# A change to a kernel

A Trainium2 kernel in raw Bass. Each change is traced through the code before it is run; then its result is given, and at the end why.

## The inputs

From the reference program:

~~~python
D_MODEL = 1024
BATCH = 1
SEQ = 512
DEPTH = 2
GLA_HEADS = 4
GLA_DK = 64
GLA_DV = 128
GLA_RANK = 16
GLA_TAU = 16.0
GLA_CHUNK = 64
DIFF_HEADS = 4
DIFF_DH = 64
DIFF_DV = 2 * DIFF_DH
Q_BLOCK = 128
A_QK = GLA_HEADS * GLA_DK
A_V = GLA_HEADS * GLA_DV
B_QK = DIFF_HEADS * 2 * DIFF_DH
B_V = DIFF_HEADS * DIFF_DV
EVEN_IN = 2 * A_QK + 2 * A_V + GLA_RANK + 2 * B_QK + B_V
EVEN_MIX = A_V + B_V
DIL_PATTERNS = ((128, 1), (512, 4), (2048, 16))
DIL_GROUPS = 3
DIL_HEADS = 4
DIL_DH = 128
ODD_IN = DIL_GROUPS * 3 * DIL_HEADS * DIL_DH
ODD_MIX = DIL_HEADS * DIL_DH
D_FF = 2816
CONV_W = 3
EPS = 1e-6
N_EVEN = (DEPTH + 1) // 2
N_ODD = DEPTH // 2
GRID_W = 64
CTX_LEN = 256
HEAD_DIM = 64
ATTN_WIDTH = D_MODEL // 2
N_Q_HEADS = ATTN_WIDTH // HEAD_DIM
N_KV_HEADS = 2
Q_GROUP = N_Q_HEADS // N_KV_HEADS
KV_WIDTH = N_KV_HEADS * HEAD_DIM
ATTN_SCALE = HEAD_DIM ** -0.5
ROPE_THETA = 10000.0
POOL_WINDOWS = (2, 4, 8, 16)
POOL_WIDTH = D_MODEL - ATTN_WIDTH
CHUNK = 128
N_MOD = 9
def setup_inputs(seed=0):
    out = dict(first_inputs(seed))
    for name, value in second_inputs(seed + 1).items():
        if name != "x":
            out[name + "_2"] = value
    return out
def setup_inputs(seed=0):
    import zlib
    import numpy as np
    out = dict(_drawn_inputs(seed))
    spreads = {}
    factors = {'norm_ffn': 2.999,
     'ev_b_a': 2.961,
     'ev_gla_gain': 6.311,
     'ev_dq_gain': 4.566,
     'ev_dk_gain': 4.969,
     'ev_lq1': 6.184,
     'ev_lk1': 8.0,
     'ev_diff_gain': 4.793,
     'od_q_gain': 8.0,
     'od_k_gain': 8.0,
     'ffn_conv_b': 6.192,
     'ctx_2': 8.0,
     'c_ctx_2': 4.253,
     'b_mod_2': 5.589,
     'norm_g_2': 3.245,
     'qk_norm_g_2': 8.0,
     'pool_scale_2': 8.0,
     'v_norm_g_2': 21.575,
     'b_sp_2': 31.081,
     'ev_lq2': 8.0,
     'ev_lk2': 8.0}
    for name, (base, spread) in spreads.items():
        noise = np.random.default_rng([zlib.crc32(name.encode()), seed]).standard_normal(out[name].shape)
        drawn = base * np.exp(spread * noise) if base else spread * noise
        out[name] = __import__('jax').numpy.asarray(drawn.astype(out[name].dtype))
    for name, factor in factors.items():
        out[name] = (out[name] * factor).astype(out[name].dtype)
    return out
~~~

## The kernel

This version passes the check below. Parts that the changes do not touch are left out, as marked.

~~~python
from contextlib import ExitStack
import numpy as np
import concourse.bass as bass
from concourse import mybir
F32 = mybir.dt.float32
F32R = mybir.dt.float32r
U32 = mybir.dt.uint32
ALU = mybir.AluOpType
ACT = mybir.ActivationFunctionType
AX_X = mybir.AxisListType.X
P = 128
D = 1024
DC = D // P
S = 512
TT = S // P
CTX = 256
FF = 2816
FC = FF // P
SLAB = 2048
# ... lines 20 to 37 left out
HALVED = {"cffn0": ("even_out", 0, "conv0"), "mix1": ("conv0", 30, "odd_in0"), "cffn1": ("odd_out", 0, "conv1"),
          "m01": ("ffn00", 30, "a_in"), "m02": ("a_out", 0, "ffn01"), "m10": ("ffn01", 30, "ffn10"),
          "m11": ("ffn10", 30, "c_in"), "m12": ("c_out", 0, "ffn11")}
EXTRA = {}
for _name, (_last, _i, _next) in HALVED.items():
    assert PLAN[_next][0] == PLAN[_last][0] + _i + 4
# ... lines 44 to 54 stand in the diff
    SQ_AT[_name], SUM_AT[_name], STAT_AT[_name] = _a, _b, _c
    _a, _b, _c = _a + len(SUMS[_name]), _b + len(SUMS[_name]) - 1, _c + (2 if _name in HALVED else 1)
HALVED_ROUNDS = {NORM_ROUND[n] for n in HALVED}
HALVED_AT = {NORM_ROUND[n]: HALVED[n][:2] for n in HALVED}
# ... lines 59 to 65 left out
def written(r, c, first_half=False):
    return ROUND[r] + c + 1 + (4 if r in HALVED_ROUNDS and c >= 4 and not first_half else 0)
# ... lines 68 to 74 stand in the diff
    _n += _k
PC = {}
_n = 0
for _name, _k in [("eps", 1), ("norm_mix", 16), ("norm_ffn", 16), ("conv_w", 2 * 3 * 2 * FC), ("conv_b", 2 * 2 * FC),
# ... lines 79 to 90 left out
SM_MAX, SM_SUM = 8, 12
# ... lines 92 to 98 left out
def build(nc, stream, mod_stream, c_rows, params, xT, ctxT, keep, k_even, k_odd, k_a, w_a2, pool_w, w_spT, b_sp, out):
    def ts(i, n):
        return bass.ts(i, n)
    with ExitStack() as es:
        def sb(name, shape, dt=F32):
            return es.enter_context(nc.sbuf_tensor(name, shape, dt))
        def sem(name):
            return es.enter_context(nc.semaphore(name))
        x = sb("x", [P, DC, S])
        h_hi = sb("h_hi", [P, DC, S], F32R)
        h_lo = sb("h_lo", [P, DC, S], F32R)
# ... lines 110 to 115 left out
        rstd = sb("rstd", [P, 2, S])
# ... lines 117 to 124 left out
        crow = sb("crow", [P, 2, D])
# ... lines 126 to 130 left out
        def scope(tensors):
            made = []
            with ExitStack() as own:
# ... lines 134 to 145 stand in the diff
            ("aq", [P, 2, S]), ("ak", [P, 2, S]), ("sag", [P, 4, S]), ("bq", [P, 4, S]), ("bk", [P, 4, S]),
            ("av", [P, TT, S]), ("bv", [P, TT, S]), ("arT", [16, S]), ("wa2", [16, 256]), ("ke", [P, NEVEN]),
# ... lines 148 to 158 left out
        _, hc_hi, hc_lo = scope([("below_hc", [P, 26 * S + 224]), ("hc_hi", [P, DC, CTX], F32R),
                                 ("hc_lo", [P, DC, CTX], F32R)])
        u, vt, wsp, bsp, sv, vss = scope([
# ... lines 162 to 169 left out
        whi_done = sem("whi_done")
        wlo_done = sem("wlo_done")
        wlo_pool_done = sem("wlo_pool_done")
        slab_done = sem("slab_done")
        half_done = sem("half_done")
        stg_ready = sem("stg_ready")
# ... lines 176 to 182 stand in the diff
        sum_done = sem("sum_done")
# ... lines 184 to 189 stand in the diff
        act_step = sem("act_step")
        pool_step = sem("pool_step")
# ... lines 192 to 194 left out
        ctx_loaded = sem("ctx_loaded")
        mod_loaded = [sem("mod_loaded0"), sem("mod_loaded1")]
        mod_col = sem("mod_col")
        crow_loaded = sem("crow_loaded")
# ... lines 199 to 202 left out
        def att_sems(n):
            return {k: sem(f"{n}_{k}") for k in ("scores", "negmax", "probs", "weights", "turned", "copied", "mixed",
                                                 "taken")}
        def hn_sems(n):
            return {k: sem(f"{n}_{k}") for k in ("sq", "stat", "rstd", "out")}
# ... lines 208 to 219 left out
        cmix = {k: sem(f"cmix_{k}") for k in ("ss", "rs", "v", "mixed", "sv")}
        DIFF_U = [(hd, t) for hd in range(4) for t in range(TT)]
        ODD_U = [(hh, r) for hh in range(2) for r in range(4)]
        A_U = [(hd, t) for hd in range(8) for t in range(TT)]
        def slab_of(name, i=0):
            return PLAN[name][0] + i
# ... lines 226 to 232 stand in the diff
            return xhi[:, EXTRA[s]] if s in EXTRA else whi[:, s % 2]
        def w_lo(s):
            return xlo[:, EXTRA[s]] if s in EXTRA else wlo[:, s % 2]
        nf, nmx = PC["norm_ffn"], PC["norm_mix"]
        PLAIN = {"mix0": nmx, "cffn0": nf, "mix1": nmx + 8, "cffn1": nf + 8}
        ADAPTED = {"ctx0": (0, 0, 1), "ctx1": (1, 24, 1), "m00": (2, 0, 0), "m01": (3, 24, 0), "m02": (4, 48, 0),
                   "m10": (5, 72, 0), "m11": (6, 96, 0), "m12": (7, 120, 0)}
        def norm_scale(norm, c):
            if norm in PLAIN:
                return par[:, PLAIN[norm] + c:PLAIN[norm] + c + 1]
            return modA[:, ADAPTED[norm][0], c:c + 1]
        def norm_shift(norm, c):
            if norm in PLAIN:
                return None
            _, k, w = ADAPTED[norm]
            return modT[:, k + c, w:w + 1]
        def projections_taken(e, name):
            end = PLAN[name][0] + PLAN[name][1]
            e.wait_ge(whi_done, end + 2)
            e.wait_ge(wlo_done, end + 2)
# ... lines 253 to 259 stand in the diff
                sp.wait_ge(wlo_done, s - 1)
                sp.wait_ge(wlo_pool_done, s - 1)
                sp.dma_start(raw[:, slot, :], at).then_inc(raw_loaded[slot], 16)
# ... lines 263 to 271 left out
            sp.wait_ge(stg_ready, SPLIT["conv1"][0] + 1)
            sp.dma_start(cx[:], ctxT.rearrange("(c p) t -> p c t", p=P)).then_inc(ctx_loaded, 16)
            loads(first, NSLAB)
            for c in range(DC):
                sp.wait_ge(x_written, written(("ffn11", 2), c))
                sp.dma_start(out[c * P:(c + 1) * P, :], x[:, c, :]).then_inc(stored, 16)
            sp.wait_ge(stored, 16 * DC)
        @block.tensor
        def _(pe):
            mm = nc.tensor.matmul
            def slab_split(s):
                pe.wait_ge(whi_done, s + 1)
                pe.wait_ge(wlo_done, s + 1)
                pe.wait_ge(wlo_pool_done, s + 1)
# ... lines 286 to 291 left out
            def half_out(s, kc, K, js, a_hi, a_lo, at):
                h, lo = w_hi(s), w_lo(s)
                for j in js:
                    w = slice(kc * 256 + j * P, kc * 256 + (j + 1) * P)
                    last = three(acc[s % 2][j][:, at:at + HS], h[:, w], lo[:, w], a_hi[:, kc, at:at + HS],
                                 a_lo[:, kc, at:at + HS], kc == 0, kc == K - 1)
                return last
            def unit_ready(norm, u):
                pe.wait_ge(hi_done, SPLIT[norm][0] + u + 1)
                pe.wait_ge(lo_done, SPLIT[norm][0] + u + 1)
            def stat(norm, k):
                cnt = len(SUMS[norm]) - 1
                a, b = (0, TOKENS[norm]) if norm not in HALVED else (k * HS, k * HS + HS)
                pe.wait_ge(sum_done, SUM_AT[norm] + (7 if norm in HALVED and k == 0 else cnt))
                if STAT_AT[norm]:
                    pe.wait_ge(rstd_ready, STAT_AT[norm])
                mm(aux[0][:, a:b], mean_of[D], ss[:, a:b], start=True, stop=True).then_inc(stat_done, 1)
# ... lines 309 to 314 stand in the diff
                    unit_ready(norm, kc)
                    for i in range(2):
                        half_out(n0 + i, kc, DC, js[i], h_hi, h_lo, 0)
                    if norm in HALVED and kc == 4:
                        stat(norm, 1)
                for i in range(2):
# ... lines 321 to 324 left out
                    last.then_inc(slab_done, 1)
# ... lines 326 to 345 left out
            def slab_out(s, slot, a_hi, a_lo, K, T, js=(0, 1), split0=None):
                slab_split(s)
                for kc in range(K):
                    if split0 is not None:
                        pe.wait_ge(hi_done, split0 + kc + 1)
                        pe.wait_ge(lo_done, split0 + kc + 1)
                    for j in js:
                        o = acc[slot][j][:, 0:T]
                        hi, lo = w_tile(whi, slot, kc, j), w_tile(wlo, slot, kc, j)
                        mm(o, hi, a_hi[:, kc, 0:T], start=(kc == 0), stop=False)
                        mm(o, hi, a_lo[:, kc, 0:T], start=False, stop=False)
                        last = mm(o, lo, a_hi[:, kc, 0:T], start=False, stop=(kc == K - 1))
                last.then_inc(slab_done, 1)
            def slab_tokens(s, slot, tiles, col0=0, ncol=256):
                slab_split(s)
                for i, tok in enumerate(tiles):
                    o = acc[slot][i // 2][:, 256 * (i % 2):256 * (i % 2) + ncol]
                    for kc in range(DC):
                        w_h = whi[:, slot, kc * 256 + col0:kc * 256 + col0 + ncol]
                        w_l = wlo[:, slot, kc * 256 + col0:kc * 256 + col0 + ncol]
                        a_h, a_l = h_hi[:, kc, tok], h_lo[:, kc, tok]
                        mm(o, a_h, w_h, start=(kc == 0), stop=False)
                        mm(o, a_l, w_h, start=False, stop=False)
                        last = mm(o, a_h, w_l, start=False, stop=(kc == DC - 1))
                last.then_inc(slab_done, 1)
            def slabs(s0, n, a_hi, a_lo, K, T, split0=None):
                peel = min(2, n) if split0 is not None else 0
                for i in range(peel):
                    slab_out(s0 + i, (s0 + i) % 2, a_hi, a_lo, K, T, split0=split0 if i == 0 else None)
                if (n - peel) // 2 > 1:
                    with pe.Fori(0, (n - peel) // 2) as i:
                        for j in range(2):
                            s = s0 + peel + j
                            slab_out(s + 2 * i, s % 2, a_hi, a_lo, K, T)
                    rest = s0 + peel + (n - peel) // 2 * 2
                else:
# ... lines 382 to 388 stand in the diff
                if middle:
                    stat(middle, 0)
                slabs(s + 2, 6, h_hi, h_lo, DC, T)
                slabs(s + 8, 8, h_hi, h_lo, DC, T)
# ... lines 393 to 402 stand in the diff
                for i in tiles:
                    n = HN[name][0] + i
                    pe.wait_ge(hn["sq"], n + 1)
                    mm(aux[n % 2][:, 0:T], mean_of[width], sq[:, n % 2, 0:T], start=True, stop=True)\
                        .then_inc(hn["stat"], 1)
# ... lines 408 to 444 left out
            toks = [slice(t * P, (t + 1) * P) for t in range(TT)]
# ... lines 446 to 523 left out
            for ps in range(2):
# ... lines 525 to 551 left out
                        last = mm(o, v, oWT[:, n % 2, b * P:(b + 1) * P], start=(b == 0), stop=(b == 5))
                    return last
# ... lines 554 to 564 stand in the diff
            head_stats("a", [0, 1], 64)
            slot = (s + 2) % 2
            slab_split(s + 2)
# ... lines 568 to 579 left out
            last.then_inc(slab_done, 1)
            pe.wait_ge(stage_loaded, 80)
# ... lines 582 to 636 left out
            pe.wait_ge(stg_ready, SPLIT["a"][0] + 8)
            halved("m02", h_hi, h_lo, DC, SPLIT["a"][0])
            ffn("ffn01", S, lead=2)
            last_halved("ffn01", "m10")
# ... lines 641 to 650 stand in the diff
                if g >= 2:
                    pe.wait_ge(cmix["sv"], g - 1)
                for t in range(TT):
                    last = mm(aux[2 + g % 2][:, t * P:(t + 1) * P], vt[:, t, g * P:(g + 1) * P], wsp[:, g, :],
                              start=True, stop=True)
                last.then_inc(cmix["mixed"], 1)
# ... lines 657 to 660 left out
        def _(act):
# ... lines 662 to 667 left out
            def split_next(s, i2=0):
                if s + 2 < NSLAB:
                    act.wait_ge(raw_loaded[s % 2], 16 * ((s + 2) // 2 + 1) + 8 * i2)
                    act.wait_ge(slab_done, s + 1 + i2)
                    A(whi[:, s % 2, :], raw[:, s % 2, :], ACT.Copy).then_inc(whi_done, 1)
            def square(norm, k):
                c, a, b = SUMS[norm][k]
                x_ready(act, norm, c, first_half=(a == 0 and b == HS and norm in HALVED))
                if k == 0:
                    if STAT_AT[norm]:
                        act.wait_ge(stat_done, STAT_AT[norm])
                    dst = ss[:, a:b]
                else:
                    if k >= 3:
                        act.wait_ge(sum_done, SUM_AT[norm] + k - 2)
                    dst = sq[:, k % 2, a:b]
                A(dst, res[TOKENS[norm]][:, c, a:b], ACT.Square).then_inc(sq_ready, 1)
            def split_extra(s):
                act.wait_ge(raw_loaded[s % 2], 16 * (s // 2 + 1))
                A(w_hi(s), raw[:, s % 2, :], ACT.Copy).then_inc(whi_done, 1)
# ... lines 688 to 694 left out
            def inverse(name, k=0):
                a, b = (0, TOKENS[name]) if name not in HALVED else (k * HS, k * HS + HS)
                act.wait_ge(stat_done, STAT_AT[name] + k + 1)
                if hn_count[0]:
                    act.wait_ge(hn["out"], hn_count[0])
                r = rstd[:, RSTD_SLOT[name], a:b]
                inv_rms(aux[0][:, a:b], r, r).then_inc(rstd_ready, 1)
            def unit_hi(norm, u):
                c, a, b = UNITS[norm][u]
                n = SPLIT[norm][0] + u
                act.wait_ge(stg_ready, n + 1)
                shift = norm_shift(norm, c)
                if shift is None:
                    A(h_hi[:, c, a:b], stgh[:, u % 4, :], ACT.Copy).then_inc(hi_done, 1)
                else:
                    A(h_hi[:, c, a:b], stgh[:, u % 4, :], ACT.Identity, bias=shift).then_inc(hi_done, 1)
            def halved(norm, then=None):
                s0 = slab_of(*HALVED[norm][:2])
                for i in range(2):
# ... lines 714 to 724 stand in the diff
                for u in range(4):
                    unit_hi(norm, u)
                square(norm, 10)
# ... lines 728 to 739 left out
            def head_square(n, src, T=S):
                if n >= 2:
                    act.wait_ge(hn["stat"], n - 1)
                A(sq[:, n % 2, 0:T], src, ACT.Square).then_inc(hn["sq"], 1)
            def head_inverse(n, T=S):
                act.wait_ge(hn["stat"], n + 1)
# ... lines 746 to 749 left out
            def head_step(name, i, s, srcs):
# ... lines 751 to 754 left out
                act.wait_ge(whi_done, s + 3)
# ... lines 756 to 770 left out
            def mod_load(m, used, i2, per):
                act.wait_ge(mod_col, used + 2 * i2)
                if isinstance(i2, int):
                    src = mod_stream[m]
# ... lines 775 to 781 stand in the diff
                    g, v = acc[slot][0][:, 0:T], acc[slot][1][:, 0:T]
# ... lines 783 to 786 left out
                    act.wait_ge(slab_done, s + 1 + i2)
                    if kind == "conv":
                        wc = PC["conv_w"] + layer * 3 * 2 * FC
                        bc = PC["conv_b"] + layer * 2 * FC
                        act.wait_ge(stg_ready, n - 1 + i2)
                        A(cg[:, b, 0:T], g, ACT.Identity, scale=par[:, bass.ds(wc + 2 * 2 * FC + c + i2, 1)],
                          bias=par[:, bass.ds(bc + c + i2, 1)]).then_inc(center_done, 1)
                        A(cv[:, b, 0:T], v, ACT.Identity, scale=par[:, bass.ds(wc + 2 * 2 * FC + FC + c + i2, 1)],
                          bias=par[:, bass.ds(bc + FC + c + i2, 1)]).then_inc(center_done, 1)
                    else:
                        act.wait_ge(stg_ready, n - 1 + i2)
                        A(sg[:, b, 0:T], g, ACT.Silu).then_inc(silu_done, 1)
# ... lines 799 to 801 left out
                    if kind == "conv":
                        act.wait_ge(tap_done, 4 * (CONV_CH[name] + c) + 2 + 4 * i2)
                        A(sg[:, b, 0:T], cg[:, b, 0:T], ACT.Silu).then_inc(silu_done, 1)
# ... lines 805 to 808 left out
                def up(s, c0, cnt, slot_mid, between=None):
# ... lines 810 to 815 left out
                    with act.Fori(0, (cnt - tail) // 2 - 1) as i:
                        for j in range(2):
                            chunk(s + 2 + j, (s + j) % 2, c0 + 2 + j, 2 * i, n0 + c0 + 2 + j,
                                  mid_hi[:, slot_mid, bass.ds(2 * i + 2 + j, 1), 0:T])
                    for j in range(cnt - tail, cnt):
# ... lines 821 to 839 stand in the diff
                    if n >= n0 + 2:
                        act.wait_ge(sems["weights"], n - 1)
                    b = n % 2
                    for c in range(ncomp):
                        w = width(n)
                        last = A(p_ap[:, b, c * S:c * S + w], flat[b][:, c * S:c * S + w], ACT.Exp, scale=scale,
                                 bias=small[:, SM_MAX + 2 * b + c:SM_MAX + 2 * b + c + 1],
# ... lines 847 to 859 left out
            def take(name, i, dst, w=S):
                s = slab_of(name, i)
                act.wait_ge(slab_done, s + 1)
                if dst is not None:
                    A(dst, acc[s % 2][0][0:dst.shape[0], 0:w], ACT.Copy)
# ... lines 865 to 873 stand in the diff
            for b in range(2):
                act.wait_ge(raw_loaded[b], 16)
                A(whi[:, b, :], raw[:, b, :], ACT.Copy).then_inc(whi_done, 1)
            load_ln_exp()
# ... lines 878 to 883 stand in the diff
            for i in range(2):
                s = slab_of("even_in", 3 + i)
                act.wait_ge(slab_done, s + 1)
# ... lines 887 to 889 left out
            act.wait_ge(crow_loaded, 16)
            A(crow[:], crow[:], ACT.Silu).then_inc(crow_ready, 1)
# ... lines 892 to 897 left out
            def gla_pair(p):
# ... lines 899 to 903 left out
                A(kk[:, p, :], gt[:, 1, :], ACT.Ln, bias=ones[:, 0:1]).then_inc(gla["abs"], 1)
# ... lines 905 to 939 left out
            act.wait_ge(slab_done, slab_of("odd_in0"))
            act.dma_start(ko[:], k_odd).then_inc(stage_loaded, 16)
            for ps in range(2):
# ... lines 943 to 949 left out
                for g in range(3):
                    s = slab_of(nm, 6 + g)
                    act.wait_ge(slab_done, s + 1)
# ... lines 953 to 957 left out
                attention(sem_odd, 8 * ps, 8 * ps + 8, lambda n: 768, 1, 128.0 ** -0.5, oP, oWT)
# ... lines 959 to 984 stand in the diff
            act.dma_start(ka[:], k_a).then_inc(stage_loaded, 16)
# ... lines 986 to 988 left out
            act.dma_start(wpool[:], pool_w.rearrange("g p n -> p g n")).then_inc(stage_loaded, 16)
            act.wait_ge(ctx_normed, 8)
            for c in range(4):
                A(hc_hi[:, c, :], cx[:, c, :], ACT.Copy).then_inc(hc_hi_done, 1)
            take("a_in", 2, kall[:, CTX:])
            head_step("a", 4, slab_of("a_in", 2), [kall[:, CTX:]])
            for c in range(4, 8):
                A(hc_hi[:, c, :], cx[:, c, :], ACT.Copy).then_inc(hc_hi_done, 1)
# ... lines 997 to 999 left out
            act.wait_ge(slab_done, slab_of("ctx_kv") + 1)
# ... lines 1001 to 1006 left out
            for j in range(8):
                split_hi(SPLIT["a"][0] + j, h_hi[:, j, :])
            halved("m02", ACT.Silu)
            ffn("ffn01", "swiglu", S, 0)
# ... lines 1011 to 1034 stand in the diff
                act.wait_ge(cmix["ss"], t + 1)
            link(A(vss[:, 4:8], vss[:, 0:4], ACT.Ln, scale=1.0 / D, bias=par[:, PC["eps"]:PC["eps"] + 1]))
            A(vss[:, 8:12], vss[:, 4:8], ACT.Exp, scale=-0.5).then_inc(cmix["rs"], 1)
# ... lines 1038 to 1043 stand in the diff
            ffn("ffn11", "swiglu", S, 0)
            last_round(slab_of("ffn11", 30))
        @block.vector
        def _(dve):
# ... lines 1048 to 1054 left out
            def split_next(s, i2=0):
                if s + 2 < NSLAB:
                    dve.wait_ge(whi_done, s + 3 + i2)
                    dve.wait_ge(slab_done, s + 1 + i2)
                    V.tensor_tensor(wlo[:, s % 2, 0:WD], raw[:, s % 2, 0:WD], whi[:, s % 2, 0:WD].bitcast(F32),
                                    ALU.subtract).then_inc(wlo_done, 1)
# ... lines 1061 to 1064 left out
            def split_extra(s):
                dve.wait_ge(whi_done, s + 1)
                V.tensor_tensor(w_lo(s)[:, 0:WD], raw[:, s % 2, 0:WD], w_hi(s)[:, 0:WD].bitcast(F32),
                                ALU.subtract).then_inc(wlo_done, 1)
# ... lines 1069 to 1095 left out
            def units(norm):
                cnt = len(UNITS[norm])
                for u in range(cnt):
                    unit_y(norm, u)
                    if u:
                        unit_lo(norm, u - 1)
                unit_lo(norm, cnt - 1)
            def residual_half(s, r, gate, first_half, order):
                if first_half:
                    dve.wait_ge(half_done, order)
                else:
                    dve.wait_ge(slab_done, s + 1)
# ... lines 1108 to 1120 left out
            def halved(norm, gate):
                r, s0 = NORM_ROUND[norm], slab_of(*HALVED[norm][:2])
                halves = 2 * list(HALVED).index(norm)
                for i in range(2):
                    residual((s0, i), r, S, gate)
# ... lines 1126 to 1137 stand in the diff
                unit_lo(norm, 0)
                unit_y(norm, 2)
# ... lines 1140 to 1179 left out
            def mod_bias(name):
                cm, m0, per, q0 = MOD[name]
                n = per * (FC - cm)
                dve.wait_ge(mod_col, q0 + 2 * (FC - cm))
# ... lines 1184 to 1187 left out
            def adapt(norms, halves):
                for n, ly, j, w in norms:
                    k = 72 * ly + 8 * (3 * j + 1)
                    g = par[:, PC["norm_g"] + 24 * ly + 8 * j:PC["norm_g"] + 24 * ly + 8 * j + 8]
                    V.scalar_tensor_tensor(out=modA[:, n, :], in0=modT[:, k:k + 8, w], scalar=1.0, in1=g, op0=ALU.add,
                                           op1=ALU.mult).then_inc(small_ready, 1)
                for n, ly, j, w in halves:
                    k = 72 * ly + 8 * (3 * j + 2)
                    V.tensor_scalar(gates[:, n, :], modT[:, k:k + 8, w], 1.0 if j == 1 else 0.5, None, ALU.mult)\
# ... lines 1197 to 1203 stand in the diff
                    g, v = acc[slot][0], acc[slot][1]
                    if kind == "conv":
                        wc = PC["conv_w"] + layer * 3 * 2 * FC
                        k0 = CONV_CH[name] + c
                        for h, (buf, ps) in enumerate(((cg, g), (cv, v))):
                            dve.wait_ge(center_done, 2 * k0 + h + 1 + 2 * i2)
                            for tap, sh in ((1, 1), (0, 2)):
                                if sh == 2:
                                    dve.wait_ge(tap_done, 4 * k0 + 2 * h + 1 + 4 * i2)
                                V.scalar_tensor_tensor(
                                    out=buf[:, b, sh:T], in0=ps[:, 0:T - sh],
                                    scalar=par[:, bass.ds(wc + tap * 2 * FC + h * FC + c + i2, 1)],
                                    in1=buf[:, b, sh:T], op0=ALU.mult, op1=ALU.add).then_inc(tap_done, 1)
# ... lines 1217 to 1224 left out
                    V.tensor_tensor(stg[:, b, 0:T], sg[:, b, 0:T], right, ALU.mult).then_inc(stg_ready, 1)
# ... lines 1226 to 1237 left out
                        for j in range(2):
                            chunk(s + 2 + j, (s + j) % 2, c0 + 2 + j, 2 * i, n0 + c0 + 2 + j)
# ... lines 1240 to 1245 stand in the diff
                up(s0 + 20, 16, 6)
                round_(s0 + 26, 1)
                if name in MOD:
# ... lines 1249 to 1261 stand in the diff
                V.scalar_tensor_tensor(out=dst, in0=src, scalar=gain, in1=rstd[:, n % 2, 0:T], op0=ALU.mult,
                                       op1=ALU.mult).then_inc(hn["out"], 1)
# ... lines 1264 to 1266 left out
            def attention(sems, n0, end, ncomp, scale, p_ap, w_ap, nblocks, after):
                def negmax(n):
# ... lines 1269 to 1279 left out
                    V.tensor_scalar(small[:, SM_MAX + 2 * b:SM_MAX + 2 * b + ncomp], small[:, 40:40 + ncomp], -scale, None,
                                    ALU.mult).then_inc(sems["negmax"], 1)
# ... lines 1282 to 1435 left out
            for ps in range(2):
# ... lines 1437 to 1455 left out
                if ps == 0:
                    dve.wait_ge(stage_loaded, 48)
# ... lines 1458 to 1471 left out
            def before_last_round():
# ... lines 1473 to 1481 stand in the diff
                    link(V.scalar_tensor_tensor(out=cx[:, c, :], in0=cx[:, c, :], scalar=norm_scale("ctx1", c),
# ... lines 1483 to 1490 stand in the diff
            halved("m01", 1)
            def a_out(i):
                t_ = qa[:, i, :] if i < 4 else kall[:, CTX:]
                g = qn if i < 4 else qn + 1
                head_out("a", i, t_, par[:, g:g + 1], t_)
            def rotary(i):
# ... lines 1497 to 1502 left out
                V.tensor_tensor(t_, rot[:, 0, :], rot[:, 1, :], ALU.add).then_inc(rope["done"], 1)
# ... lines 1504 to 1542 left out
            for g in range(4):
# ... lines 1544 to 1546 left out
                V.tensor_scalar(stg[:, (n0 + 4 + g) % 2, :], acc[g // 2][g % 2][:], par[:, pc:pc + 1], None,
                                ALU.mult).then_inc(stg_ready, 1)
            halved("m02", 2)
            ffn("ffn01", "swiglu", S, 0, 3,
                early=lambda: adapt([(5, 1, 0, 0), (6, 1, 1, 0)], [(4, 1, 0, 0), (5, 1, 1, 0)]))
            halved("m10", 3)
            ffn("ffn10", "swiglu", S, 0, 4, early=lambda: adapt([(7, 1, 2, 0)], [(6, 1, 2, 0)]))
            halved("m11", 4)
            for i in range(8):
# ... lines 1556 to 1565 stand in the diff
                dve.wait_ge(cmix["mixed"], g + 1)
                src = aux[2 + g % 2][:].rearrange("p (t n) -> p t n", n=P)
                V.scalar_tensor_tensor(out=sv[:, g % 2, :].rearrange("p (t n) -> p t n", n=P), in0=src,
                                       scalar=par[:, vn + g:vn + g + 1],
                                       in1=bsp[:, g:g + 1, :].to_broadcast([P, TT, P]), op0=ALU.mult, op1=ALU.add)\
                    .then_inc(cmix["sv"], 1)
                dve.wait_ge(cmix["sv"], g + 1)
                stg_free(n0 + g)
                V.tensor_tensor(stg[:, (n0 + g) % 2, :], sv[:, g % 2, :], u[:, g, :], ALU.mult).then_inc(stg_ready, 1)
# ... lines 1575 to 1578 left out
        def _(pool):
# ... lines 1580 to 1592 left out
            def split_extra(s):
                pool.wait_ge(whi_done, s + 1)
                G.tensor_tensor(w_lo(s)[:, WD:], raw[:, s % 2, WD:], w_hi(s)[:, WD:].bitcast(F32), ALU.subtract)\
                    .then_inc(wlo_pool_done, 1)
# ... lines 1597 to 1614 left out
            def split_h(name, T=S, first=0, count=8):
# ... lines 1616 to 1620 left out
            def ffn(name, T):
                s0, n0 = slab_of(name), SPLIT[name][0]
                def up(s, c0, cnt, slot_mid):
                    with pool.Fori(0, cnt // 2) as i:
                        for j in range(2):
                            split_w((s + j) % 2, s + j + 3 + 2 * i, s + j + 1 + 2 * i)
                            pool.wait_ge(hi_done, n0 + c0 + j + 1 + 2 * i)
                            G.tensor_tensor(mid_lo[:, slot_mid, bass.ds(2 * i + j, 1), 0:T],
                                            stg[:, (n0 + c0 + j) % 2, 0:T].unsqueeze(1),
                                            mid_hi[:, slot_mid, bass.ds(2 * i + j, 1), 0:T].bitcast(F32),
                                            ALU.subtract).then_inc(lo_done, 1)
                up(s0, 0, 8, 0)
                up(s0 + 8, 8, 8, 1)
                splits(s0 + 16, 4)
                up(s0 + 20, 16, 6, 0)
                splits(s0 + 26, 4)
                splits(s0 + 30, 4)
# ... lines 1638 to 1691 left out
def wide(w, at, n):
    return [slab(w, [(at + 256 * i, at + 256 * i + 256)]) for i in range(n)]
def weight_stream(i):
# ... lines 1695 to 1713 left out
    s += [slab(wa, pair[0:4]), slab(wa, pair[4:8])] + wide(wa, 512, 1) + wide(wa, 768, 2)
    s += wide(wa, 512, 1)
    woa = g["w_out_a_2"][0]
# ... lines 1717 to 1723 stand in the diff
def modulation_stream(w_mod):
    w = np.asarray(w_mod).reshape(2, D, N_MOD * DC, P).transpose(0, 2, 3, 1)
# ... lines 1726 to 1808 left out
~~~

## The check

Each version is built for the chip and then run in the instruction-level simulator with its race detector on. The run must end, and the outputs must be finite and agree with the reference within bounds. A version can fail by a data race, a semaphore race, a deadlock, NaN or inf, wrong values, a read of memory that it has not written, or a refusal by the build. The simulator fills memory that was never written with NaN and refuses most reads of bytes that still belong to an earlier tile.

## Change 1, to the kernel above

~~~diff
--- before.py
+++ after.py
@@ -44,11 +44,15 @@
     for _j in range(2):
         EXTRA[PLAN[_next][0] + _j] = _j
 HS = S // 2
+PAD_MID = 456
 RSTD_SLOT = {n: 1 if n == "m00" else 0 for n in NORM}
 TOKENS = {n: CTX if n in ("ctx0", "ctx1") else S for n in NORM}
 SUMS = {n: [(c, 0, S) for c in range(4)] + [(c, a, a + HS) for a in (0, HS) for c in range(4, 8)] if n in HALVED
         else [(c, 0, TOKENS[n]) for c in range(8)] for n in NORM}
 UNITS = {n: [(c, a, a + HS) for a in range(0, TOKENS[n], HS) for c in range(8)] for n in NORM}
+UNITS["m00"] = UNITS["m00"][8:] + UNITS["m00"][:8]
+def m00_units_at(k):
+    return range(2 * k, 2 * k + 2) if k < 4 else range(k + 4, k + 5)
 SQ_AT, SUM_AT, STAT_AT = {}, {}, {}
 _a = _b = _c = 0
 for _name in NORM:
@@ -68,7 +72,7 @@
 SPLIT = {}
 _n = 0
 for _name, _k in [("mix0", 16), ("even", 8), ("cffn0", 16), ("conv0", FC), ("mix1", 16), ("odd", 4), ("cffn1", 16),
-                  ("conv1", FC), ("ctx0", 8), ("ctx_ffn", FC), ("m00", 16), ("ffn00", FC), ("m01", 16),
+                  ("conv1", FC), ("ctx0", 8), ("ctx_ffn", FC), ("ffn00", FC), ("m01", 16),
                   ("a", 8), ("m02", 16), ("ffn01", FC), ("m10", 16), ("ffn10", FC), ("m11", 16), ("c", 8), ("m12", 16),
                   ("ffn11", FC)]:
     SPLIT[_name] = (_n, _k)
@@ -134,12 +138,12 @@
                 for name, shape, *dt in tensors:
                     made.append(own.enter_context(nc.sbuf_tensor(name, shape, dt[0] if dt else F32)))
             return made
-        mid_hi, mid_lo, sg, cg, cv = scope([
-            ("mid_hi", [P, 2, 8, S], F32R), ("mid_lo", [P, 2, 8, S], F32R), ("sg", [P, 2, S]),
+        _, mid_hi, mid_lo, sg, cg, cv = scope([
+            ("below_mid", [P, PAD_MID]), ("mid_hi", [P, 2, 8, S], F32R), ("mid_lo", [P, 2, 8, S], F32R), ("sg", [P, 2, S]),
             ("cg", [P, 2, S]), ("cv", [P, 2, S])])
-        _, cx = scope([("below_cx", [P, 38 * S]), ("cx", [P, DC, CTX])])
+        _, cx = scope([("below_cx", [P, PAD_MID + 38 * S]), ("cx", [P, DC, CTX])])
         res = {S: x, CTX: cx}
-        _, xhi, _, xlo = scope([("below_xhi", [P, 8 * S]), ("xhi", [P, 2, SLAB], F32R), ("below_xlo", [P, 8 * S]),
+        _, xhi, _, xlo = scope([("below_xhi", [P, PAD_MID + 8 * S]), ("xhi", [P, 2, SLAB], F32R), ("below_xlo", [P, 8 * S]),
                                 ("xlo", [P, 2, SLAB], F32R)])
         stgh = stg[:].rearrange("p b (h n) -> p (b h) n", n=HS)
         (aq, ak, sag, bq, bk, av, bv, arT, wa2, ke, gt, decay, attm, gb, kk, kkT, gst) = scope([
@@ -176,7 +180,7 @@
         hi_done = sem("hi_done")
         lo_done = sem("lo_done")
         x_written = sem("x_written")
-        x_loaded = sem("x_loaded")
+        x_loaded = [sem(f"x_loaded{c}") for c in range(DC)]
         par_loaded = sem("par_loaded")
         stage_loaded = sem("stage_loaded")
         sq_ready = sem("sq_ready")
@@ -184,6 +188,9 @@
         hc_hi_done = sem("hc_hi_done")
         hc_lo_done = sem("hc_lo_done")
         ctx_normed = sem("ctx_normed")
+        m00_y = sem("m00_y")
+        m00_hi = sem("m00_hi")
+        m00_lo = sem("m00_lo")
         stat_done = sem("stat_done")
         rstd_ready = sem("rstd_ready")
         dve_step = sem("dve_step")
@@ -226,7 +233,7 @@
         def x_ready(e, norm, c, first_half=False):
             r = NORM_ROUND[norm]
             if r is None:
-                e.wait_ge(ctx_loaded if norm == "ctx0" else x_loaded, 16)
+                e.wait_ge(ctx_loaded if norm == "ctx0" else x_loaded[c], 16)
             else:
                 e.wait_ge(x_written, written(r, c, first_half))
         def w_hi(s):
@@ -253,7 +260,8 @@
         block = es.enter_context(nc.Block())
         @block.sync
         def _(sp):
-            sp.dma_start(x[:], xT.rearrange("(c p) t -> p c t", p=P)).then_inc(x_loaded, 16)
+            for c in range(DC):
+                sp.dma_start(x[:, c, :], xT[c * P:(c + 1) * P, :]).then_inc(x_loaded[c], 16)
             for s in range(2):
                 sp.dma_start(raw[:, s, :], stream[s]).then_inc(raw_loaded[s], 16)
             def load(s, slot, at):
@@ -309,6 +317,17 @@
             def first_pair(norm, js0=(0, 1)):
                 n0 = slab_of(HALVED[norm][2]) if norm in HALVED else slab_of("even_in")
                 js = (js0, (0, 1))
+                if norm not in HALVED:
+                    for at in (0, HS):
+                        for i in range(2):
+                            slab_split(n0 + i)
+                            for kc in range(DC):
+                                if i == 0:
+                                    unit_ready(norm, 8 * at // HS + kc)
+                                last = half_out(n0 + i, kc, DC, js[i], h_hi, h_lo, at)
+                            if at:
+                                last.then_inc(slab_done, 1)
+                    return
                 for i in range(2):
                     slab_split(n0 + i)
                 for kc in range(DC):
@@ -382,7 +401,7 @@
                     rest = s0 + peel
                 for s in range(rest, s0 + n):
                     slab_out(s, s % 2, a_hi, a_lo, K, T)
-            def ffn(name, T, split_h=None, lead=0, middle=None, early=None):
+            def ffn(name, T, split_h=None, lead=0, middle=None):
                 s, n0 = slab_of(name), SPLIT[name][0]
                 if not lead:
                     slabs(s, 2, h_hi, h_lo, DC, T, split0=split_h)
@@ -393,10 +412,13 @@
                 slabs(s + 16, 4, mid_hi[:, 0], mid_lo[:, 0], 8, T, split0=n0)
                 slabs(s + 20, 6, h_hi, h_lo, DC, T)
                 slabs(s + 26, 4, mid_hi[:, 1], mid_lo[:, 1], 8, T, split0=n0 + 8)
-                if early:
-                    stat(early, 0)
-            def last_round(name, T):
-                slabs(slab_of(name, 30), 4, mid_hi[:, 0], mid_lo[:, 0], 6, T, split0=SPLIT[name][0] + 16)
+            def last_round(name, T, after=None):
+                s = slab_of(name, 30)
+                for i in range(4):
+                    slab_out(s + i, (s + i) % 2, mid_hi[:, 0], mid_lo[:, 0], 6, T,
+                             split0=SPLIT[name][0] + 16 if i == 0 else None)
+                    if after and i == 0:
+                        stat(after, 0)
             def last_halved(name, norm):
                 halved(norm, mid_hi[:, 0], mid_lo[:, 0], 6, SPLIT[name][0] + 16)
             def head_stats(name, tiles, width, T=S):
@@ -554,11 +576,12 @@
                 pe.wait_ge(masks_ready, 3)
                 attention(sem_odd, 8 * ps, 8 * ps + 8, odd_scores, lambda n: 6, oW, odd_mix)
             halved("cffn1", h_hi, h_lo, 4, SPLIT["odd"][0])
-            ffn("conv1", S, lead=2, early="ctx0")
-            last_round("conv1", S)
+            ffn("conv1", S, lead=2)
+            last_round("conv1", S, after="ctx0")
             ffn("ctx_ffn", CTX, split_h=SPLIT["ctx0"][0], middle="m00")
             last_round("ctx_ffn", CTX)
-            unit_ready("m00", 15)
+            pe.wait_ge(m00_hi, 16)
+            pe.wait_ge(m00_lo, 16)
             ffn("ffn00", S, middle="ctx1")
             last_halved("ffn00", "m01")
             s = slab_of("a_in")
@@ -641,10 +664,10 @@
             ffn("ffn10", S, lead=2)
             last_halved("ffn10", "m11")
             s = slab_of("c_in")
-            for i in range(2, 4):
+            for i in range(2, 6):
+                slab_tokens(s + i, (s + i) % 2, toks)
+            for i in (6, 7):
                 slab_out(s + i, (s + i) % 2, h_hi, h_lo, DC, S)
-            for i in range(4):
-                slab_tokens(s + 4 + i, (s + 4 + i) % 2, toks)
             pe.wait_ge(cmix["v"], TT)
             pe.wait_ge(stage_loaded, 112)
             for g in range(8):
@@ -714,11 +737,13 @@
                     split_next(s0 + i)
                     square(norm, 2 * i)
                     square(norm, 2 * i + 1)
-                for i in range(2):
-                    split_extra(s0 + 4 + i)
+                split_extra(s0 + 4)
                 load_ln_exp()
-                for k in range(4, 8):
-                    square(norm, k)
+                square(norm, 4)
+                square(norm, 5)
+                split_extra(s0 + 5)
+                square(norm, 6)
+                square(norm, 7)
                 inverse(norm, 0)
                 square(norm, 8)
                 square(norm, 9)
@@ -775,7 +800,7 @@
                 else:
                     src = mod_stream[bass.ds(m + per * i2, 1), :, :].rearrange("a p n -> (a p) n")
                 act.dma_start(mraw[:, m % 2], src).then_inc(mod_loaded[m % 2], 16)
-            def ffn(name, kind, T, layer, middle=None, early=None):
+            def ffn(name, kind, T, layer, middle=None, early=None, each=None):
                 s0, n0 = slab_of(name), SPLIT[name][0]
                 def chunk(s, slot, c, i2, n, dst):
                     b = n % 2
@@ -821,19 +846,25 @@
                         chunk(s + j, (s + j) % 2, c0 + j, 0, n0 + c0 + j, mid_hi[:, slot_mid, j, 0:T])
                 up(s0, 0, 8, 0, middle)
                 up(s0 + 8, 8, 8, 1)
-                for s in range(s0 + 16, s0 + 20):
-                    split_next(s)
+                for i in range(4):
+                    split_next(s0 + 16 + i)
+                    if each:
+                        each(i)
                 up(s0 + 20, 16, 6, 0)
-                for s in range(s0 + 26, s0 + 30):
-                    split_next(s)
+                for i in range(4):
+                    split_next(s0 + 26 + i)
+                    if each:
+                        each(4 + i)
                 if early:
                     early()
-            def last_round(s0, norm=None):
+            def last_round(s0, norm=None, each=None):
                 for i in range(4):
                     split_next(s0 + i)
                     if norm:
                         square(norm, 2 * i)
                         square(norm, 2 * i + 1)
+                    if each:
+                        each(8 + i)
             def attention(sems, n0, end, width, ncomp, scale, p_ap, wt_ap):
                 def expo(n):
                     act.wait_ge(sems["negmax"], n + 1)
@@ -865,9 +896,6 @@
                 split_next(s)
             act.dma_start(par[:], params).then_inc(par_loaded, 16)
             act.dma_start(kp[:], keep).then_inc(par_loaded, 16)
-            act.dma_start(crow[:].rearrange("p w n -> p (w n)"), c_rows).then_inc(crow_loaded, 16)
-            act.dma_start(ke[:], k_even).then_inc(stage_loaded, 16)
-            act.dma_start(wa2[:], w_a2).then_inc(stage_loaded, 16)
             act.wait_ge(par_loaded, 32)
             for k in range(8):
                 square("mix0", k)
@@ -878,6 +906,9 @@
             inverse("mix0")
             for k in range(16):
                 unit_hi("mix0", k)
+            act.dma_start(crow[:].rearrange("p w n -> p (w n)"), c_rows).then_inc(crow_loaded, 16)
+            act.dma_start(ke[:], k_even).then_inc(stage_loaded, 16)
+            act.dma_start(wa2[:], w_a2).then_inc(stage_loaded, 16)
             take("even_in", 0, arT[:])
             take("even_in", 1, aq[:, 0, :])
             take("even_in", 2, ak[:, 0, :])
@@ -959,26 +990,35 @@
             for j in range(4):
                 split_hi(SPLIT["odd"][0] + j, h_hi[:, j, :])
             halved("cffn1", ACT.Silu)
-            def ctx_in():
+            def ctx_squares():
                 for k in range(8):
                     square("ctx0", k)
                 load_ln_exp()
-                inverse("ctx0")
-                for u in range(8):
-                    unit_hi("ctx0", u)
-            ffn("conv1", "conv", S, 1, early=ctx_in)
-            last_round(slab_of("conv1", 30), "m00")
+            ffn("conv1", "conv", S, 1, early=ctx_squares)
+            split_next(slab_of("conv1", 30))
+            inverse("ctx0")
+            square("m00", 0)
+            square("m00", 1)
+            for k in range(8):
+                unit_hi("ctx0", k)
+            for i in range(1, 4):
+                split_next(slab_of("conv1", 30 + i))
+                square("m00", 2 * i)
+                square("m00", 2 * i + 1)
             def m00_inverse():
                 load_ln_exp()
                 inverse("m00")
-            def m00_units():
-                for u in range(16):
-                    unit_hi("m00", u)
+            def m00_units(k):
+                for u in m00_units_at(k):
+                    c, a, b = UNITS["m00"][u]
+                    act.wait_ge(m00_y, u + 1)
+                    A(h_hi[:, c, a:b], stgh[:, 1 + 2 * (u % 2), :], ACT.Identity, bias=norm_shift("m00", c))\
+                        .then_inc(m00_hi, 1)
             def ctx1_inverse():
                 load_ln_exp()
                 inverse("ctx1")
-            ffn("ctx_ffn", "swiglu", CTX, 0, middle=m00_inverse, early=m00_units)
-            last_round(slab_of("ctx_ffn", 30), "ctx1")
+            ffn("ctx_ffn", "swiglu", CTX, 0, middle=m00_inverse, each=m00_units)
+            last_round(slab_of("ctx_ffn", 30), "ctx1", each=m00_units)
             ffn("ffn00", "swiglu", S, 0, middle=ctx1_inverse)
             halved("m01")
             act.wait_ge(slab_done, slab_of("a_in"))
@@ -1011,24 +1051,25 @@
             halved("m10", ACT.Silu)
             ffn("ffn10", "swiglu", S, 0)
             halved("m11", ACT.Gelu_apprx_tanh)
-            act.wait_ge(slab_done, slab_of("c_in"))
-            act.dma_start(wsp[:], w_spT.rearrange("g q p -> q g p")).then_inc(stage_loaded, 16)
-            act.dma_start(bsp[:], b_sp).then_inc(stage_loaded, 16)
-            for i in range(4):
-                s = slab_of("c_in", i)
+            def c_u(i):
+                s = slab_of("c_in", i if i < 2 else i + 4)
                 act.wait_ge(slab_done, s + 1)
                 for j in range(2):
                     A(u[:, 2 * i + j, :], acc[s % 2][j][:], ACT.Gelu_apprx_tanh)
                 split_next(s)
+            c_u(0)
+            c_u(1)
+            act.dma_start(wsp[:], w_spT.rearrange("g q p -> q g p")).then_inc(stage_loaded, 16)
+            act.dma_start(bsp[:], b_sp).then_inc(stage_loaded, 16)
             for i in range(4):
-                s = slab_of("c_in", 4 + i)
+                s = slab_of("c_in", 2 + i)
                 act.wait_ge(slab_done, s + 1)
                 for j in range(2):
                     A(vt[:, 2 * j:2 * j + 2, 256 * i:256 * i + 256],
                       acc[s % 2][j][:].rearrange("p (t n) -> p t n", n=256), ACT.Gelu_apprx_tanh)
                 split_next(s)
             load_ln_exp()
-            act.wait_ge(whi_done, slab_of("c_out") + 2)
+            act.wait_ge(whi_done, slab_of("c_in", 5) + 3)
             for t in range(TT):
                 A(sv[:].rearrange("p b n -> p (b n)"), vt[:, t, :], ACT.Square, accum_out=vss[:, t:t + 1])\
                     .then_inc(cmix["ss"], 1)
@@ -1038,6 +1079,8 @@
             act.wait_ge(cmix["rs"], 1)
             for t in range(2):
                 A(vt[:, t, :], vt[:, t, :], ACT.Copy, scale=vss[:, 8 + t:9 + t]).then_inc(cmix["v"], 1)
+            c_u(2)
+            c_u(3)
             for j in range(8):
                 split_hi(SPLIT["c"][0] + j, h_hi[:, j, :])
             halved("m12", ACT.Silu)
@@ -1126,12 +1169,12 @@
                     if i:
                         add_square(norm, 2)
                     add_square(norm, 2 * i + 1)
-                for i in range(2):
-                    split_extra(s0 + 4 + i)
+                split_extra(s0 + 4)
                 for i in (2, 3):
                     residual_half(s0 + i, r, gate, True, halves + i - 1)
                     add_square(norm, 2 * i)
                     add_square(norm, 2 * i + 1)
+                split_extra(s0 + 5)
                 residual_half(s0 + 2, r, gate, False, None)
                 unit_y(norm, 0)
                 unit_y(norm, 1)
@@ -1197,7 +1240,7 @@
                         .then_inc(small_ready, 1)
                 adapted[0] += len(norms) + len(halves)
                 dve.wait_ge(small_ready, 1 + adapted[0])
-            def ffn(name, kind, T, layer, gate, middle=None, early=None):
+            def ffn(name, kind, T, layer, gate, middle=None, early=None, each=None):
                 s0, n0 = slab_of(name), SPLIT[name][0]
                 def chunk(s, slot, c, i2, n):
                     b = n % 2
@@ -1240,6 +1283,8 @@
                 def round_(s, r):
                     for i in range(4):
                         residual((s, i), (name, r), T, gate)
+                        if each:
+                            each(4 * r + i)
                 up(s0, 0, 8, middle)
                 up(s0 + 8, 8, 8)
                 round_(s0 + 16, 0)
@@ -1249,13 +1294,15 @@
                     mod_bias(name)
                 if early:
                     early()
-            def last_round(name, T, gate, norm=None):
+            def last_round(name, T, gate, norm=None, each=None):
                 for i in range(4):
                     residual((slab_of(name, 30), i), (name, 2), T, gate)
                     if norm:
                         if i:
                             add_square(norm, 2 * i)
                         add_square(norm, 2 * i + 1)
+                    if each:
+                        each(8 + i)
             def head_out(name, i, src, gain, dst, T=S):
                 n = HN[name][0] + i
                 dve.wait_ge(hn["rstd"], n + 1)
@@ -1473,9 +1520,26 @@
                 adapt([(0, 0, 0, 1), (1, 0, 1, 1), (2, 0, 0, 0), (3, 0, 1, 0)], [(0, 0, 0, 1), (1, 0, 0, 0)])
                 for k in range(1, 8):
                     add_square("ctx0", k)
-                units("ctx0")
+            def ctx_units(k):
+                if k == 8:
+                    units("ctx0")
             ffn("conv1", "conv", S, 1, None, early=before_last_round)
-            last_round("conv1", S, None, "m00")
+            last_round("conv1", S, None, "m00", each=ctx_units)
+            def m00_units(k):
+                for u in m00_units_at(k):
+                    c, a, b = UNITS["m00"][u]
+                    y = stgh[:, 1 + 2 * (u % 2), :]
+                    dve.wait_ge(rstd_ready, STAT_AT["m00"] + 1)
+                    if u >= 2:
+                        dve.wait_ge(m00_hi, u - 1)
+                        dve.wait_ge(m00_lo, u - 1)
+                    V.scalar_tensor_tensor(out=y, in0=x[:, c, a:b], scalar=norm_scale("m00", c),
+                                           in1=rstd[:, RSTD_SLOT["m00"], a:b], op0=ALU.mult, op1=ALU.mult)\
+                        .then_inc(m00_y, 1)
+                    dve.wait_ge(m00_hi, u + 1)
+                    V.scalar_tensor_tensor(out=h_lo[:, c, a:b], in0=y, scalar=norm_shift("m00", c),
+                                           in1=h_hi[:, c, a:b].bitcast(F32), op0=ALU.add, op1=ALU.subtract)\
+                        .then_inc(m00_lo, 1)
             def ctx1_norm():
                 dve.wait_ge(rstd_ready, STAT_AT["ctx1"] + 1)
                 for c in range(8):
@@ -1483,8 +1547,8 @@
                                                 in1=rstd[:, RSTD_SLOT["ctx1"], 0:CTX], op0=ALU.mult, op1=ALU.mult))
                     V.tensor_scalar(cx[:, c, :], cx[:, c, :], norm_shift("ctx1", c), None, ALU.add)\
                         .then_inc(ctx_normed, 1)
-            ffn("ctx_ffn", "swiglu", CTX, 0, 0, early=lambda: units("m00"))
-            last_round("ctx_ffn", CTX, 0, "ctx1")
+            ffn("ctx_ffn", "swiglu", CTX, 0, 0, each=m00_units)
+            last_round("ctx_ffn", CTX, 0, "ctx1", each=m00_units)
             qn = PC["qkn"]
             ffn("ffn00", "swiglu", S, 0, 1, middle=ctx1_norm,
                 early=lambda: adapt([(4, 0, 2, 0)], [(2, 0, 1, 0), (3, 0, 2, 0)]))
@@ -1556,10 +1620,12 @@
                 s = slab_of("c_in", i)
                 dve.wait_ge(whi_done, s + 3)
                 split_next(s)
+                if i == 5:
+                    dve.wait_ge(cmix["rs"], 1)
+                    for t in range(2, TT):
+                        V.tensor_scalar(vt[:, t, :], vt[:, t, :], vss[:, 8 + t:9 + t], None, ALU.mult)\
+                            .then_inc(cmix["v"], 1)
             dve.wait_ge(stage_loaded, 112)
-            dve.wait_ge(cmix["rs"], 1)
-            for t in range(2, TT):
-                V.tensor_scalar(vt[:, t, :], vt[:, t, :], vss[:, 8 + t:9 + t], None, ALU.mult).then_inc(cmix["v"], 1)
             vn = PC["v_norm"]
             n0 = SPLIT["c"][0]
             for g in range(8):
@@ -1717,7 +1783,8 @@
     s += wide(np.concatenate([woa[a:b] for a, b in pair] + [woa[512:]]), 0, 4)
     s += ffn_slabs(w13[0, 1], w2[0, 1])
     s += ffn_slabs(w13[1, 0], w2[1, 0])
-    s += wide(g["w_in_c_2"][0], 0, 8) + wide(g["w_out_c_2"][0], 0, 4)
+    wc = g["w_in_c_2"][0]
+    s += wide(wc, 0, 2) + wide(wc, 1024, 4) + wide(wc, 512, 2) + wide(g["w_out_c_2"][0], 0, 4)
     s += ffn_slabs(w13[1, 1], w2[1, 1])
     assert len(s) == NSLAB
     return np.stack(s)
~~~

### Trace

1. Hunks in diff order.
- Tables: PAD_MID=456. UNITS["m00"] has its second half first. m00_units_at(k) is added. SPLIT loses the 16 m00 entries.
- Scopes: mid_*, cx, xhi and xlo shift up 456 floats.
- Semaphores: x_loaded becomes eight. m00_y, m00_hi and m00_lo are new.
- x arrives in eight DMAs.
- PE: first_pair gets a mix0 branch, stat("ctx0") follows slab 30 of conv1, ffn00 waits on m00_hi/m00_lo, and c_in order changes.
- ACT: halved reorders split_extra. `each` hooks are added. crow/ke/wa2 DMAs move later. ctx0 and m00 work moves, and c_u is split.
- DVE: the mirror of these.
- Stream: w_in_c order is 0,2 / 1024,4 / 512,2.

2. Offsets, in floats. mid_hi is 456..8648, mid_lo 8648..16840, and sg/cg/cv follow to 19912 = 456+38·512. cx is 19912..21960. xhi is 4552..8648, equal to mid_hi slot 1. xlo is 12744..16840, equal to mid_lo slot 1. The aliases stay consistent. Growth is 1824 bytes at most, and the total cannot be formed.

3. Who meets the shifted xhi? In the c scope, whose unpack starts u, vt, wsp, the sizes suggested by use are u 0..4096, vt 4096..8192 and wsp 8192..9216. Old xhi ended at 8192, while the new one reaches 8648, inside wsp. The wsp DMA used to go at slab_done c_in. It now follows c_u(1), whose `act.wait_ge(slab_done, s + 1)` means c_in+2, after both EXTRA slabs have been read. vt is first written after c_in+3. c_u(0) writes u 0..1024 over mid_hi slot 0, which ffn10's last slabs finished before c_in. No overlap is live.

4. The same question for `ko` and `ka`: both DMAs are issued after slab_done reaches only the start of odd_in0 or a_in, while EXTRA slabs are unread. Their offsets are in left-out lines, so this stays open. hc_hi at 13536 lay inside old xlo across both slots (12288..16384) and still does. Its added reach is only into bytes of the same slab pair. Some of the waits before it are left out.

5. x DMAs: `xT[c * P:(c + 1) * P, :]` into x[:, c, :] is the old rearrangement chunk by chunk. Each has its own semaphore and a full 16. square("mix0", k) waits x_loaded[k] for all eight c before inverse, so DVE unit_y after rstd_ready sees every chunk.

6. first_pair, mix0. at=0: slab 0 takes kc 0..7 with units 0..7, then slab 1. at=256: units 8..15, since 8*256//256=8. slab_done rises only on the second half, slab 0 then slab 1. Does start=True at column 256 harm columns 0..255 of the same bank? The PSUM page of the Trainium skill says the first flag clears bits over the bank, not data, and the first half has already had its last kc. Nothing more accumulates there.

7. DMAs of crow, ke and wa2 now follow 16 unit_hi. Those depend on DVE and PE for mix0 only. The visible `act.wait_ge(crow_loaded, 16)` stands later. The stage_loaded order is unchanged.

8. halved. ACT: split_extra(s0+4), squares 4, 5, split_extra(s0+5), squares 6, 7, inverse. DVE: split_extra(s0+4), half 2, adds 4, 5, half 3, adds 6, 7, split_extra(s0+5). Can they cross? DVE adds 4, 5 need ACT squares 4, 5, which need the half-2 x_written, already past. ACT square 6 needs half 3, which needs half_done from PE on slab s0+3, split by split_next(s0+1). DVE's whi_done wait s0+6 comes after ACT has passed it. There is no cycle, and the counter order s0+5, s0+6 is kept.

9. ctx0. ACT ctx_squares gives eight squares, and DVE adds 1..7 in before_last_round. PE runs slab 30, then stat("ctx0"), and ACT inverse waits stat_done. Then square("m00",0) waits x_written for c=0, from DVE residual 30. That needs slab_done 31, which is earlier. DVE add_square m00 1 follows, then ctx_units(8) runs units("ctx0"), paired with ACT's eight unit_hi before split_next(31). Overwriting ss and sq[1] is safe, because stat_done implies the sums were complete. h_hi 0:256 is overwritten in the last round, where PE reads mid only.

10. m00 units, indices. k=0..3 gives 0..7 (columns 256:512), and k=4..11 gives 8..15 (columns 0:256), 16 in all. Is h_hi 0:256 still read by ctx_ffn? Its last reader is slab s0+25. k=4 follows split_next(s0+26), which waits slab_done s0+27. In k=0 only columns 256:512 are written, which ctx_ffn at T=256 does not read. DVE writes h_lo after m00_hi, which inherits that wait.

11. m00 staging: stgh slot 1+2*(u%2) is 1 or 3, the upper halves of stg. ctx_ffn uses stg[:, b, 0:256], slots 0 and 2. Trip u=0: y, m00_y=1, ACT, m00_hi=1, lo, m00_lo=1. u=2 waits both ≥1, so slot 1 is free. u=15 waits 14, meaning unit 13. Each semaphore has one incrementing engine in order. ffn00 writes all of stg only after PE passed m00_hi 16 and m00_lo 16 and raised slab_done. Its SPLIT base drops 16 for all users and parity holds.

12. rstd: m00 uses slot 1, and ctx1 inverse writes slot 0. rstd_ready STAT_AT["m00"]+1 is reached in the middle hook, before k=0. In the last round ACT does split, two squares, each(8+i), and DVE does residual, adds, each(8+i). Square 4 needs two sums, given at i=0 and i=1.

13. c_in: the stream gives u 0..511 at slabs 0, 1, v at 2..5, and u 512..1023 at 6, 7. PE tokens 2..5 and slab_out 6, 7 agree, and c_u(2), c_u(3) read slabs 6, 7. ACT waits whi_done c_in+8, raised by its own split_next(c_in+5). DVE at i=5 first splits, then waits rs, so PE slab 7 gets its wlo. DVE i=6 waits for c_u(2)'s split, after rs. DVE's later reads of u follow whi_done c_in+10, raised after c_u(3). No cycle.

14. Operands: the new DVE ops are scalar_tensor_tensor and tensor_scalar on SBUF with [P,1] scalars starting at partition 0. PE's split0 use in last_round equals the earlier peel.

15. Weighing: no printed line fails. Left open are the ko/ka positions against shifted EXTRA slabs and the unseen space total. The riskiest new access is m00 writing h_hi 0:256 during ctx_ffn, closed by `act.wait_ge(slab_done, s + 1 + i2)` in split_next(s0+26). A pass is expected, with a race from the shift as the alternative.

Verdict before the run: it passes the check (chance of passing: 77 in 100).

### Result

The version passed the check. It also gave the right result on a Trainium2 chip.

## Why change 1 passed

A near version failed with a data race:

~~~text
RaceCondition: Single-core race (core 0)
WRITE(wsp) without proper synchronization with prior op READ(xhi) which is PE instruction #14606, but this WRITE is only synchronized with PE instructions through #14586. The current op is SDMA packets on HWDGE queue of Activation (qActDynamicHW) engines 0,1,2,3,4,5,6,7,8,9,10,11,12,13,14,15 (#152 on engine 0).
Prior Instruction I-12344 :  PE Matmult out=[dt.float32@banks0_set:[[1024, 128], [1, 256]]] in=[dt.float32r@h_lo_set+3072:[[4096, 128], [1, 256]], dt.float32r@xhi_set+3584:[[4096, 128], [1, 128]]] start_tensor_calc=False stop_tensor_calc=False tile_size=(128, 128) tile_position=(0, 0) 
[cut]
~~~

From that version to this one:

~~~diff
--- before.py
+++ after.py
@@ -1052,7 +1052,4 @@
             ffn("ffn10", "swiglu", S, 0)
             halved("m11", ACT.Gelu_apprx_tanh)
-            act.wait_ge(slab_done, slab_of("c_in"))
-            act.dma_start(wsp[:], w_spT.rearrange("g q p -> q g p")).then_inc(stage_loaded, 16)
-            act.dma_start(bsp[:], b_sp).then_inc(stage_loaded, 16)
             def c_u(i):
                 s = slab_of("c_in", i if i < 2 else i + 4)
@@ -1063,4 +1060,6 @@
             c_u(0)
             c_u(1)
+            act.dma_start(wsp[:], w_spT.rearrange("g q p -> q g p")).then_inc(stage_loaded, 16)
+            act.dma_start(bsp[:], b_sp).then_inc(stage_loaded, 16)
             for i in range(4):
                 s = slab_of("c_in", 2 + i)
~~~

The change is most fragile where "below_xhi" grows by `PAD_MID`. In floats, xhi moves from 4096..8192 to 4552..8648. From the indexing of u (8 by 512) and vt (4 by 1024), wsp likely begins at 8192; its scope line is left out. In the kernel before the change xhi ended there, so a wsp load issued at `act.wait_ge(slab_done, slab_of("c_in"))` touched none of it.

The near version keeps that early load with the shifted xhi. That count says nothing of slabs c_in and c_in+1, which are read from xhi. Its message names WRITE(wsp) against a PE read at xhi+3584. That is slot 1, kc 6: 4552+3584 = 8136, through 8263, which crosses 8192. Slot 1 holds slab c_in+1.

Here the load follows `c_u(1)`, whose `act.wait_ge(slab_done, s + 1)` demands c_in+2. PE increments slab_done for c_in+1 with its last matmul, so every xhi read is complete before the Activation queue issues the DMA. The rule comes from the code and the message: a write into aliased bytes must be ordered after the last reader's completion, here by a wait for its count. This version also gave the right result on the chip.

The trace in hindsight. Step 3 decided it: it placed wsp at 8192..9216, saw xhi reach 8648, and closed the overlap with c_u(1)'s wait for c_in+2. The near version's message agrees with that placement: the read it names covers 8136..8263, and wsp overlaps it. Step 3 rested on sizes inferred from use. Step 4 left the ko and ka positions open because their scope lines are not printed, and treated hc_hi only briefly; step 2 left the space total open. The pass settles these for the build and the race detector, and the chip run gave right values. The trace's closing alternative, a race from the shift, is what the near version shows, though step 15 named ko/ka for it.

To carry over. When padding shifts a scope that aliases other scopes, recompute the end of each shifted buffer against every tensor loaded early over it, and check that the load's wait counts the last read of that buffer.
